# Redistribution of transpose copies, residual-norm steps and low-part splits across engines in the trunk kernel

A Trainium2 kernel in raw Bass, reviewed for correctness before it was run.

## The reference

~~~python
import jax, jax.numpy as jnp
from jax import lax
import numpy as np
D_MODEL = 1024
BATCH = 1
SEQ = 512
DEPTH = 1
CHUNK = 128
A_HEADS = 4
A_HEAD_DIM = 128
A_WIDTH = A_HEADS * A_HEAD_DIM
POOL_WINDOWS = (2, 4, 8, 16)
B_GROUP_DIM = 128
B_WIDTH = len(POOL_WINDOWS) * B_GROUP_DIM
C_WIDTH = 512
CONV_WIDTH = 3
N_BRANCH = 3
IN_SPLIT_SIZES = (A_WIDTH, A_WIDTH, B_WIDTH, C_WIDTH, C_WIDTH, C_WIDTH, N_BRANCH * D_MODEL)
IN_COLS = sum(IN_SPLIT_SIZES)
_FF_RAW = -(-8 * D_MODEL // 3)
D_FF = -(-_FF_RAW // 256) * 256
N_MOD = 6
EPS = 1e-6
kernel_name = "hybrid_gmlp_pool_conv_gated_trunk"
def rmsnorm(x, g):
    xf = x.astype(jnp.float32)
    xf = xf * lax.rsqrt(jnp.mean(xf * xf, axis=-1, keepdims=True) + EPS)
    return xf.astype(x.dtype) * g
def layernorm(x, g, b):
    xf = x.astype(jnp.float32)
    mu = jnp.mean(xf, axis=-1, keepdims=True)
    var = jnp.mean(jnp.square(xf - mu), axis=-1, keepdims=True)
    return ((xf - mu) * lax.rsqrt(var + EPS)).astype(x.dtype) * g + b
def modulate(h, shift, scale):
    return h * (1.0 + scale[:, None, :]) + shift[:, None, :]
def split_cols(z):
    parts, off = [], 0
    for n in IN_SPLIT_SIZES:
        parts.append(z[..., off:off + n])
        off += n
    return parts
def gmlp_branch(u, v, ln_g, ln_b, w_s, b_s):
    bsz, seq, _ = v.shape
    v = layernorm(v, ln_g, ln_b)
    vc = v.reshape(bsz, seq // CHUNK, CHUNK, A_HEADS, A_HEAD_DIM)
    mask = jnp.tril(jnp.ones((CHUNK, CHUNK), dtype=w_s.dtype))
    w = w_s * mask[None]
    s = jnp.einsum('hts,bnshd->bnthd', w, vc) + jnp.transpose(b_s)[None, None, :, :, None]
    return u * s.reshape(bsz, seq, A_WIDTH)
def pool_branch(xb, pool_w, pool_scale):
    bsz, seq, _ = xb.shape
    xf = xb.astype(jnp.float32)
    cs = jnp.pad(jnp.cumsum(xf, axis=1), ((0, 0), (1, 0), (0, 0)))
    pos = jnp.arange(seq)
    outs = []
    for g, win in enumerate(POOL_WINDOWS):
        sl = slice(g * B_GROUP_DIM, (g + 1) * B_GROUP_DIM)
        csg = cs[..., sl]
        lag = jnp.pad(csg, ((0, 0), (win - 1, 0), (0, 0)))[:, :seq]
        cnt = jnp.minimum(pos + 1, win).astype(jnp.float32)[None, :, None]
        outs.append((csg[:, 1:] - lag) / cnt - xf[..., sl])
    p = jnp.stack(outs, axis=2).astype(xb.dtype)
    y = jnp.einsum('bsgc,gcd->bsgd', p, pool_w).reshape(bsz, seq, B_WIDTH)
    return y * pool_scale
def conv_branch(bg, cg, h, conv_w):
    seq = h.shape[1]
    z = cg * h
    zp = jnp.pad(z, ((0, 0), (CONV_WIDTH - 1, 0), (0, 0)))
    y = conv_w[0] * zp[:, 0:seq]
    for k in range(1, CONV_WIDTH):
        y = y + conv_w[k] * zp[:, k:k + seq]
    return bg * y
def setup_inputs(seed: int = 0) -> dict:
    key = jax.random.key(seed)
    ks = jax.random.split(key, 24)
    f32 = jnp.float32
    nrm = lambda k, shape, scale: (jax.random.normal(k, shape, f32) * scale).astype(f32)
    L, D = DEPTH, D_MODEL
    return {
        "x": nrm(ks[0], (BATCH, SEQ, D), 1.0),
        "c": nrm(ks[1], (BATCH, D), 1.0),
        "w_mod": nrm(ks[2], (L, D, N_MOD * D), 0.5 * D ** -0.5),
        "b_mod": nrm(ks[3], (L, N_MOD * D), 0.02),
        "g_mix": 1.0 + nrm(ks[4], (L, D), 0.05),
        "w_in": nrm(ks[5], (L, D, IN_COLS), D ** -0.5),
        "gm_ln_g": 1.0 + nrm(ks[6], (L, A_WIDTH), 0.05),
        "gm_ln_b": nrm(ks[7], (L, A_WIDTH), 0.02),
        "gm_w_s": nrm(ks[8], (L, A_HEADS, CHUNK, CHUNK), CHUNK ** -0.5),
        "gm_b_s": 1.0 + nrm(ks[9], (L, A_HEADS, CHUNK), 0.05),
        "w_pa": nrm(ks[10], (L, A_WIDTH, D), A_WIDTH ** -0.5),
        "pool_w": nrm(ks[11], (L, len(POOL_WINDOWS), B_GROUP_DIM, B_GROUP_DIM), B_GROUP_DIM ** -0.5),
        "pool_scale": 1.0 + nrm(ks[12], (L, B_WIDTH), 0.1),
        "w_pb": nrm(ks[13], (L, B_WIDTH, D), B_WIDTH ** -0.5),
        "conv_w": nrm(ks[14], (L, CONV_WIDTH, C_WIDTH), CONV_WIDTH ** -0.5),
        "w_pc": nrm(ks[15], (L, C_WIDTH, D), C_WIDTH ** -0.5),
        "w_o": nrm(ks[16], (L, D, D), D ** -0.5),
        "g_ffn": 1.0 + nrm(ks[17], (L, D), 0.05),
        "w_13": nrm(ks[18], (L, D, 2 * D_FF), D ** -0.5),
        "w_2": nrm(ks[19], (L, D_FF, D), D_FF ** -0.5),
        "g_final": 1.0 + nrm(ks[20], (D,), 0.05),
    }
def reference(x, c, w_mod, b_mod, g_mix, w_in, gm_ln_g, gm_ln_b, gm_w_s, gm_b_s, w_pa,
              pool_w, pool_scale, w_pb, conv_w, w_pc, w_o, g_ffn, w_13, w_2, g_final):
    bsz, seq, d = x.shape
    c_act = jax.nn.silu(c)
    for l in range(DEPTH):
        mod = (c_act @ w_mod[l] + b_mod[l]).reshape(bsz, N_MOD, d)
        shift1, scale1, gate1 = mod[:, 0], mod[:, 1], mod[:, 2]
        shift2, scale2, gate2 = mod[:, 3], mod[:, 4], mod[:, 5]
        h = modulate(rmsnorm(x, g_mix[l]), shift1, scale1)
        z = h @ w_in[l]
        u_a, v_a, x_b, bg_c, cg_c, h_c, gate_logits = split_cols(z)
        y_a = gmlp_branch(jax.nn.gelu(u_a), jax.nn.gelu(v_a), gm_ln_g[l], gm_ln_b[l],
                          gm_w_s[l], gm_b_s[l]) @ w_pa[l]
        y_b = pool_branch(x_b, pool_w[l], pool_scale[l]) @ w_pb[l]
        y_c = conv_branch(bg_c, cg_c, h_c, conv_w[l]) @ w_pc[l]
        g = jax.nn.sigmoid(gate_logits).reshape(bsz, seq, N_BRANCH, d)
        merged = g[:, :, 0] * y_a + g[:, :, 1] * y_b + g[:, :, 2] * y_c
        x = x + gate1[:, None, :] * (merged @ w_o[l])
        h = modulate(rmsnorm(x, g_ffn[l]), shift2, scale2)
        ab = h @ w_13[l]
        a, b = ab[..., :D_FF], ab[..., D_FF:]
        x = x + gate2[:, None, :] * ((jax.nn.silu(a) * b) @ w_2[l])
    return rmsnorm(x, g_final)
_drawn_inputs = setup_inputs
def setup_inputs(seed=0):
    import zlib
    import numpy as np
    out = dict(_drawn_inputs(seed))
    spreads = {}
    factors = {'gm_ln_g': 8.0, 'gm_ln_b': 42.775, 'gm_b_s': 8.0, 'pool_scale': 3.924, 'g_ffn': 4.259}
    for name, (base, spread) in spreads.items():
        noise = np.random.default_rng([zlib.crc32(name.encode()), seed]).standard_normal(out[name].shape)
        drawn = base * np.exp(spread * noise) if base else spread * noise
        out[name] = __import__('jax').numpy.asarray(drawn.astype(out[name].dtype))
    for name, factor in factors.items():
        out[name] = (out[name] * factor).astype(out[name].dtype)
    return out
~~~

## The kernel before

This version passed the check below.

Parts that the change does not touch are left out, as marked.

~~~python
import concourse.bass as bass
from concourse import mybir
from contextlib import ExitStack
fp32 = mybir.dt.float32
fp32r = mybir.dt.float32r
ALU = mybir.AluOpType
ACT = mybir.ActivationFunctionType
P = 128
D = 1024
SEQ = 512
TT = SEQ // P
KD = D // P
HEADS = 4
WIDTH = 512
KW = WIDTH // P
WINDOWS = (2, 4, 8, 16)
DFF = 2816
KF = DFF // P
EPS = 1e-6
RING = 4
SLOT = 1024
BIG = 3 * KW * P
PAD = 16
COL_U, COL_V, COL_XB, COL_BG, COL_CG, COL_HC, COL_GATE = 0, 512, 1024, 1536, 2048, 2560, 3072
N_A = 0
N_U0 = N_A + KD
N_XB = N_U0 + 1
N_CONV = N_XB + 4
N_C = N_CONV + 12
N_WO = N_C + 4 * KD
N_UP = N_WO + KD
N_DOWN = N_UP + 2 * KF
N_END = N_DOWN + KF
AHEAD = 2
V_C, V_GMIX, V_GFFN, V_PSC, V_CONV, V_LNG, V_LNB, V_END = 0, 8, 16, 24, 28, 40, 44, 48
YA, YB, YC, MERGED = 0, 4, 8, 12
# ... lines 37 to 39 left out
def build(nc, x, c, w_mod, b_mod, g_mix, w_in, gm_ln_g, gm_ln_b, gm_w_s, gm_b_s, w_pa, pool_w,
          pool_scale, w_pb, conv_w, w_pc, w_o, g_ffn, w_13, w_2, g_final, out):
    ctx = ExitStack()
    with ctx:
        def sb(name, shape, dt=fp32):
            return ctx.enter_context(nc.sbuf_tensor(name, shape, dt))
        def sem(name):
            return ctx.enter_context(nc.semaphore(name))
        x_tok = sb("x_tok", [P, TT, D])
        raw_w = sb("raw_w", [P, BIG + 3 * SLOT])
        w_hi = sb("w_hi", [P, BIG + 3 * SLOT], fp32r)
# ... lines 51 to 90 left out
        c_rows = pads[0:KD, 1, PAD:PAD + P]
        flat_x = x_tok[:, :, :].rearrange("p t d -> p (t d)")
        v_tok = [flat_x[:, i * 512:(i + 1) * 512] for i in range(4)]
        u_gelu = [flat_x[:, 2048 + i * 512:2048 + (i + 1) * 512] for i in range(4)]
        sig = [flat_x[:, i * 512:(i + 1) * 512] for i in range(3)]
        merge = [flat_x[:, 1536 + i * 512:1536 + (i + 1) * 512] for i in range(2)]
        ps = [ctx.enter_context(nc.psum_tensor(f"bank{i}", [P, 512], fp32)) for i in range(8)]
# ... lines 98 to 117 left out
        s_xn = sem("x_normed")
        s_xt = sem("x_transposed")
        s_xta = sem("x_transposed_copied_act")
        s_xtd = sem("x_transposed_copied_dve")
        s_acc = sem("mod_accumulated")
        s_red = sem("mod_reduced")
# ... lines 124 to 163 left out
        s_h2d = sem("h2_read_dve")
        s_h2hi = sem("h2_hi_ready")
        s_h2lo = sem("h2_lo_ready")
        s_a = sem("silu_ready")
        s_g = sem("hidden_ready")
# ... lines 169 to 188 left out
        def mod_slot(i):
            return mod_w[:, i * 2048:(i + 1) * 2048].rearrange("p (k m n) -> p k m n", k=KD, m=2)
        def tile_low(engine, t):
            engine.tensor_tensor(h_lo[:, :, t * P:(t + 1) * P], h2_tmp.rearrange("p (k s) -> p k s", k=KD),
                                 h_hi[:, :, t * P:(t + 1) * P].bitcast(fp32), ALU.subtract).then_inc(s_h2lo, 1)
        block = ctx.enter_context(nc.Block())
        @block.sync
        def _(sp):
# ... lines 197 to 222 left out
            for t in range(TT):
                sp.dma_start(x_tok[:, t, :], x[t * P:(t + 1) * P, :]).then_inc(s_x[t], 16)
            load_mod_w(0, 0, 0, 0, KD // 2)
            for dst, src in ((V_GMIX, g_mix), (V_GFFN, g_ffn), (V_PSC, pool_scale), (V_CONV, conv_w),
# ... lines 227 to 294 left out
            for t in range(TT):
                sp.dma_start(x_tok[:, t, :], x[t * P:(t + 1) * P, :]).then_inc(s_x[t], 16)
            for k in range(6, KD):
                load_rows(N_WO + k, w_o, k)
# ... lines 299 to 306 left out
            for t in range(TT):
                for q in range(2):
# ... lines 309 to 312 left out
                    sp.dma_start(out[t * P:(t + 1) * P, q * 512:(q + 1) * 512],
                                 x_tok[:, t, q * 512:(q + 1) * 512]).then_inc(s_out, 16)
            sp.wait_ge(s_out, 16 * 2 * TT)
        @block.gpsimd
        def _(pool):
            nc.gpsimd.memset(mod_b[:, :, :], 0.0).then_inc(s_zero, 1)
            nc.gpsimd.memset(ident[:, :], 0.0).then_inc(s_zero, 1)
            pool.wait_ge(s_zero, 2)
            nc.gpsimd.affine_select(out=ident[:, :], in_=ident[:, :], compare_op=ALU.not_equal, fill=1.0,
                                    base=0, pattern=[[-1, P]], channel_multiplier=1).then_inc(s_const, 1)
            nc.gpsimd.memset(half[:, :], -0.5)
            nc.gpsimd.memset(ones[:, :], 1.0)
            nc.gpsimd.memset(pads[:, :, 0:PAD], 0.0)
            for i in range(PAD):
                last = nc.gpsimd.memset(recip[:, i:i + 1], 1.0 / (i + 1))
            last.then_inc(s_const, 1)
            pool.wait_ge(s_const, 2)
            steps = 0
            def inverse_root(i, t, width, source, scale):
                nonlocal steps
                nc.gpsimd.tensor_scalar(ms[:, i, t:t + width], source, scale, EPS, ALU.mult, ALU.add)\
                    .then_inc(s_ms, 1)
                steps += 1
                pool.wait_ge(s_ms, steps)
                return nc.gpsimd.tensor_tensor(rstd[:, i, t:t + width], ms[:, i, t:t + width],
                                               half[:, t:t + width], ALU.pow)
            for t in range(TT):
                pool.wait_ge(s_ssq, t + 1)
                inverse_root(0, t, 1, ssq[:, 0, t:t + 1], 1.0 / D).then_inc(s_rstd, 1)
            def h_low(k):
                pool.wait_ge(s_hhi, k + 1)
                nc.gpsimd.tensor_tensor(h_lo[:, k, :], tmp[:, (k % 2) * 512:(k % 2 + 1) * 512],
                                        h_hi[:, k, :].bitcast(fp32), ALU.subtract).then_inc(s_hlo, 1)
            for n in range(N_U0 + 1):
                if n >= 1:
                    h_low(n - 1)
                width = 896 if n < N_U0 else SLOT
                pool.wait_ge(s_whi, n + 1)
                nc.gpsimd.tensor_tensor(lo(n, width), raw(n, width), hi(n, width).bitcast(fp32),
                                        ALU.subtract).then_inc(s_wlo, 1)
            pool.wait_ge(s_small, 48)
            nc.gpsimd.affine_select(out=ws_raw.rearrange("p (h s) -> p h s", h=HEADS),
                                    in_=ws_raw.rearrange("p (h s) -> p h s", h=HEADS),
                                    compare_op=ALU.is_ge, fill=0.0, base=0,
                                    pattern=[[0, HEADS], [-1, P]], channel_multiplier=1).then_inc(s_mask, 1)
            pool.wait_ge(s_mv, TT)
            inverse_root(1, 0, TT, mv[:, :, 1], 1.0).then_inc(s_lnr, 1)
            def last_root(i, first):
                nonlocal steps
                t = TT - 1
                pool.wait_ge(s_ssq, first)
                nc.gpsimd.tensor_scalar(ssq[:, i, t:t + 1], ssq_last[:, 2 * i:2 * i + 1], 1.0 / D, EPS,
                                        ALU.mult, ALU.add).then_inc(s_ms, 1)
                steps += 1
                pool.wait_ge(s_ms, steps)
                pool.wait_ge(s_ssq, first + 1)
                nc.gpsimd.tensor_scalar(ms[:, i + 1, t:t + 1], ssq_last[:, 2 * i + 1:2 * i + 2], 1.0 / D,
                                        ssq[:, i, t:t + 1], ALU.mult, ALU.add).then_inc(s_ms, 1)
                steps += 1
                pool.wait_ge(s_ms, steps)
                nc.gpsimd.tensor_tensor(rstd[:, i + 1, t:t + 1], ms[:, i + 1, t:t + 1], half[:, t:t + 1],
                                        ALU.pow).then_inc(s_rstd, 1)
            for i, base in ((1, TT), (2, 2 * TT + 1)):
                for t in range(TT - 1):
                    pool.wait_ge(s_ssq, base + t + 1)
                    inverse_root(i + 1, t, 1, ssq[:, i, t:t + 1], 1.0 / D).then_inc(s_rstd, 1)
                    if i == 1 and t == 1:
                        pool.wait_ge(s_h2hi, 1)
                        tile_low(nc.gpsimd, 0)
                last_root(i, base + TT)
        @block.scalar
        def _(act):
            def split_hi(n, it=None, step=RING, width=SLOT):
                big = n >= N_C + 3 and n <= N_WO - 1 and (n - N_C) % 4 == 3
                s = n % RING
                before = 16 * (n // RING + 1)
                each = 16
                if s == 0:
                    first = (N_C + 3) // RING
                    extra = min(max(n // RING + 1 - first, 0), KD) * 32
                    before += extra
                    if it is not None and big:
                        each = 48
                act.wait_ge(s_raw[s], before if it is None else it * each + before)
                if n >= RING:
                    act.wait_ge(s_used, n - 3 if it is None else it * step + (n - 3))
                nc.scalar.activation(hi(n, width), raw(n, width), ACT.Copy).then_inc(s_whi, 1)
            act.dma_start(c_rows, c.rearrange("o (k p) -> (o k) p", p=P)).then_inc(s_cl, 16)
            act.wait_ge(s_vecsb, 1)
            nc.scalar.activation(c_act[:, :], vec[:, V_C:V_C + KD], ACT.Silu).then_inc(s_c, 1)
            def square(t, i):
                if t >= 1:
                    act.wait_ge(s_ssq, t)
                nc.scalar.activation(tmp[:, :], x_tok[:, t, :], ACT.Square,
                                     accum_out=ssq[:, i, t:t + 1]).then_inc(s_ssq, 1)
            def x_copy(t):
                act.wait_ge(s_xt, 2 * t + 1)
                nc.scalar.activation(x_tok[:, t, 0:512], ps[2 * (t % 3)][:, :], ACT.Copy).then_inc(s_xta, 1)
            for t in range(TT):
                act.wait_ge(s_x[t], 16)
                square(t, 0)
            x_copy(0)
            x_copy(1)
            split_hi(0, width=896)
            x_copy(2)
            x_copy(3)
            def h_block(k):
                act.wait_ge(s_ab, k + 1)
                act.wait_ge(s_xtd, TT)
                act.wait_ge(s_xta, TT)
                if k >= 2:
                    act.wait_ge(s_hlo, k - 1)
                buf = tmp[:, (k % 2) * 512:(k % 2 + 1) * 512]
                nc.scalar.activation(buf.rearrange("p (t s) -> p t s", t=TT), x_tok[:, :, k * P:(k + 1) * P],
                                     ACT.Identity, bias=b1[:, k:k + 1], scale=a1[:, k:k + 1]).then_inc(s_h, 1)
                act.wait_ge(s_h, k + 1)
                nc.scalar.activation(h_hi[:, k, :], buf, ACT.Copy).then_inc(s_hhi, 1)
            h_block(0)
            split_hi(1, width=896)
            for k in range(KD - 1):
                split_hi(k + 2, width=896 if k + 2 < KD else SLOT)
                h_block(k + 1)
            split_hi(N_U0 + 1)
            split_hi(N_U0 + 2)
            for t in range(TT):
                act.wait_ge(s_first, t + 1)
                nc.scalar.activation(v_tok[t], ps[t][:, :], ACT.Gelu_apprx_tanh).then_inc(s_vg, 1)
            for i in range(1, HEADS):
                if i < HEADS - 1:
                    act.wait_ge(s_first, TT + i)
                else:
                    act.wait_ge(s_used, KD)
                nc.scalar.activation(u_gelu[i], ps[3 + i][:, :], ACT.Gelu_apprx_tanh).then_inc(s_ug, 1)
            act.wait_ge(s_used, N_U0 + 1)
            nc.scalar.activation(u_gelu[0], ps[7][:, :], ACT.Gelu_apprx_tanh).then_inc(s_ug, 1)
            def xb_copy(g):
                act.wait_ge(s_used, N_XB + g + 1)
                if g >= 1:
                    act.wait_ge(s_p, g)
                nc.scalar.activation(pads[:, 0, PAD:PAD + SEQ], ps[g][:, :], ACT.Copy).then_inc(s_xb, 1)
            def yb_hi(g):
                act.wait_ge(s_pm, g + 1)
                nc.scalar.activation(act_hi[:, YB + g, :], ps[7][:, :], ACT.Copy,
                                     scale=vec[:, V_PSC + g:V_PSC + g + 1]).then_inc(s_ybhi, 1)
            def cg_copy(cc):
                act.wait_ge(s_used, N_CONV + 3 * cc + 1)
                if cc >= 1:
                    act.wait_ge(s_z, cc)
                nc.scalar.activation(cg_sb, ps[3 * cc % 6][:, :], ACT.Copy).then_inc(s_cg, 1)
            def ya_hi(h):
                act.wait_ge(s_ya, h + 1)
                nc.scalar.activation(act_hi[:, YA + h, :], pads[:, 2, PAD:PAD + SEQ], ACT.Copy).then_inc(s_yahi, 1)
            def yc_hi(cc):
                act.wait_ge(s_yc, cc + 1)
                nc.scalar.activation(act_hi[:, YC + cc, :], yc_sb, ACT.Copy).then_inc(s_ychi, 1)
            todo = {0: [(xb_copy, 0)], 1: [(xb_copy, 1)], 2: [(xb_copy, 2), (yb_hi, 0)],
                    3: [(xb_copy, 3), (yb_hi, 1)], 4: [(cg_copy, 0), (ya_hi, 0)], 5: [(yb_hi, 2)],
# ... lines 470 to 476 left out
            def gate_copy(row, pair, j):
                act.wait_ge(s_red, 2 * j + (KD + pair + 1))
                nc.scalar.activation(gate_row[row][:, bass.ds(j * P, P)], ps[4][:, 0:P], ACT.Copy)\
                    .then_inc(s_row, 1)
            with act.Fori(0, KD) as j:
# ... lines 482 to 490 left out
                act.wait_ge(s_m, j + 1)
                nc.scalar.activation(act_hi[:, bass.ds(j + MERGED, 1), :], merge[0], ACT.Copy).then_inc(s_mhi, 1)
                gate_copy(1, 1, j)
            for n in range(N_WO + AHEAD, N_UP):
                split_hi(n)
            def square1(t):
                act.wait_ge(s_x1, t + 1)
                if t >= 2:
                    act.wait_ge(s_x1t, 2 * (t - 1))
                nc.scalar.activation(x1n[t % 2], x_tok[:, t, :], ACT.Square,
                                     accum_out=ssq[:, 1, t:t + 1]).then_inc(s_ssq, 1)
            def square1_last(q):
                act.wait_ge(s_x1, TT + q)
                act.wait_ge(s_x1t, 2 * (TT - 2))
                nc.scalar.activation(x1n[1][:, q * 512:(q + 1) * 512], x_tok[:, TT - 1, q * 512:(q + 1) * 512],
                                     ACT.Square, accum_out=ssq_last[:, 2 + q:3 + q]).then_inc(s_ssq, 1)
            def h2_part(t):
                act.wait_ge(s_x1t, 2 * t + 1)
                if t >= 1:
                    act.wait_ge(s_h2lo, t)
                for k in range(4):
                    last = nc.scalar.activation(h2_tmp[:, k * P:(k + 1) * P], ps[2 * t][:, k * P:(k + 1) * P],
                                                ACT.Identity, bias=cols2[:, 0, k:k + 1], scale=a2[:, k:k + 1])
                last.then_inc(s_h2a, 1)
            def h2_high(t):
                act.wait_ge(s_h2a, t + 1)
                act.wait_ge(s_h2d, t + 1)
                nc.scalar.activation(h_hi[:, :, t * P:(t + 1) * P], h2_tmp.rearrange("p (k s) -> p k s", k=KD),
                                     ACT.Copy).then_inc(s_h2hi, 1)
            square1(0)
            h2_part(0)
            square1(1)
            h2_high(0)
            h2_part(1)
            h2_high(1)
            split_hi(N_UP)
            square1(2)
            split_hi(N_UP + 1)
            split_hi(N_UP + 2)
            square1_last(0)
            h2_part(2)
            square1_last(1)
            split_hi(N_UP + 3)
            h2_high(2)
            h2_part(3)
            h2_high(3)
            def silu(f, it=None):
                act.wait_ge(s_used, N_UP + 2 * f + 1 if it is None else it * 4 + (N_UP + 2 * f + 1))
                if it is not None:
                    act.wait_ge(s_g, it * 2 + (f - 1))
                nc.scalar.activation(pads[:, f, 0:512], ps[2 * f][:, :], ACT.Silu).then_inc(s_a, 1)
            def hidden_hi(f, it=None):
                act.wait_ge(s_g, f + 1 if it is None else it * 2 + (f + 1))
                at = f if it is None else bass.ds(it * 2 + f, 1)
                nc.scalar.activation(act_hi[:, at, :], tmp[:, f * 512:(f + 1) * 512], ACT.Copy).then_inc(s_ghi, 1)
            silu(0)
            split_hi(N_UP + 4)
            hidden_hi(0)
            split_hi(N_UP + 5)
            silu(1)
            hidden_hi(1)
            with act.Fori(1, KF // 2) as i:
                for f in range(2):
                    n = N_UP + 2 * f
                    split_hi(n + AHEAD, it=i)
# ... lines 556 to 560 left out
            for t in range(TT - 1):
                act.wait_ge(s_x2, t + 1)
                if t >= 1:
                    act.wait_ge(s_ssq, 2 * TT + 1 + t)
                nc.scalar.activation(pads[:, 0:2, 0:512], x_tok[:, t, :].rearrange("p (a b) -> p a b", a=2),
                                     ACT.Square, accum_out=ssq[:, 2, t:t + 1]).then_inc(s_ssq, 1)
            act.wait_ge(s_ssq, 3 * TT)
            for q in range(2):
                act.wait_ge(s_x2, TT + q)
                nc.scalar.activation(pads[:, q, 0:512], x_tok[:, TT - 1, q * 512:(q + 1) * 512],
                                     ACT.Square, accum_out=ssq_last[:, 4 + q:5 + q]).then_inc(s_ssq, 1)
            act.wait_ge(s_xg, 2)
            act.wait_ge(s_rstd, 3 * TT)
            nc.scalar.activation(x_tok[:, TT - 1, 512:D], tmp[:, 512:D], ACT.Copy,
                                 scale=rstd[:, 3, TT - 1:TT]).then_inc(s_ol, 1)
        @block.vector
        def _(dve):
            part = {"first": 0, "each": 0, "it": None, "steps": 0}
            def link(ins, meanwhile=None):
                part["steps"] += 1
                ins.then_inc(s_dve, 1)
                if meanwhile:
                    meanwhile()
                n = part["first"] + part["steps"]
                dve.wait_ge(s_dve, n if part["it"] is None else part["it"] * part["each"] + n)
# ... lines 586 to 590 left out
            nc.vector.tensor_copy(vec[:, 0:KD], ps[6][:, 0:KD]).then_inc(s_vecsb, 1)
            def x_copy(t):
                dve.wait_ge(s_xt, 2 * t + 2)
                nc.vector.tensor_copy(x_tok[:, t, 512:1024], ps[2 * (t % 3) + 1][:, :]).then_inc(s_xtd, 1)
            def x_norm(t):
                dve.wait_ge(s_rstd, t + 1)
                nc.vector.tensor_scalar(x_tok[:, t, :], x_tok[:, t, :], rstd[:, 0, t:t + 1], None, ALU.mult)\
                    .then_inc(s_xn, 1)
            def mod_pair(v, buf, i, it=None, landed=None, landed2=None, meanwhile=None):
                dve.wait_ge(s_mod[i], landed)
                if it is not None or v >= 2:
                    dve.wait_ge(s_red, v - 1 if it is None else it * 2 + (v - 1))
                acc = mod_acc[:, i, :]
                piece = mod_w[:, buf * 2048:(buf + 1) * 2048].rearrange("p (k n) -> p k n", k=KD)
                for k in range(KD):
                    if k == KD // 2 and landed2 is not None:
                        dve.wait_ge(s_mod2[i], landed2)
                    ins = nc.vector.scalar_tensor_tensor(out=acc, in0=piece[:, k, :], scalar=c_act[:, k:k + 1],
                                                         in1=acc if k else mod_b[:, i, :],
                                                         op0=ALU.mult, op1=ALU.add)
                    if k < KD - 1:
                        link(ins, (meanwhile or {}).get(k))
                ins.then_inc(s_acc, 1)
            def columns1(k):
                dve.wait_ge(s_red, k + 1)
                nc.vector.tensor_copy(b1[:, k:k + 1], ps[7][:, 0:1])
                nc.vector.scalar_tensor_tensor(out=a1[:, k:k + 1], in0=ps[7][:, 1:2], scalar=1.0,
                                               in1=vec[:, V_GMIX + k:V_GMIX + k + 1],
                                               op0=ALU.add, op1=ALU.mult).then_inc(s_ab, 1)
            dve.wait_ge(s_c, 1)
            def first_tiles():
                for t in range(3):
                    x_norm(t)
                    if t >= 1:
                        x_copy(t - 1)
            mod_pair(0, 0, 0, landed=48, landed2=32, meanwhile={3: first_tiles, 5: lambda: x_norm(3)})
            dve.wait_ge(s_vect, 2)
            nc.vector.tensor_copy(vec[:, KD:V_END], ps[6][:, KD:V_END]).then_inc(s_vecsb, 1)
            x_copy(2)
            dve.wait_ge(s_vecsb, 2)
            columns1(0)
            x_copy(3)
            for v in range(1, KD):
                mod_pair(v, v % 2, v % 2, landed=48 * (v // 2 + 1), landed2=32 * (v // 2 + 1),
                         meanwhile={2: lambda: columns1(v - 1)} if v >= 2 else None)
            columns1(KD - 1)
            dve.wait_ge(s_wlo, N_U0 + 1)
            split_lo(N_U0 + 1)
            split_lo(N_U0 + 2)
            for t in range(TT):
                dve.wait_ge(s_vg, t + 1)
                link(nc.vector.bn_stats(stats[:, t, :], v_tok[t]))
                nc.vector.bn_aggr(mv[:, t, :], stats[:, t, :]).then_inc(s_mv, 1)
            def v_norm():
                dve.wait_ge(s_lnr, 1)
                for t in range(TT):
                    nc.vector.tensor_scalar(v_tok[t], v_tok[t], mv[:, t, 0:1], rstd[:, 1, t:t + 1],
                                            ALU.subtract, ALU.mult).then_inc(s_vn, 1)
            def pool(g):
                win = WINDOWS[g]
                dve.wait_ge(s_xb, g + 1)
                src = 0
                for lev in range(g + 1):
                    lag = 1 << lev
                    dst = 1 + lev % 2
# ... lines 656 to 713 left out
            def conv_gate(cc):
# ... lines 715 to 717 left out
                nc.vector.tensor_tensor(act_lo[:, YC + cc, :], yc_sb, act_hi[:, YC + cc, :].bitcast(fp32),
                                        ALU.subtract).then_inc(s_yclo, 1)
            todo = {0: [(v_norm,), (pool, 0)], 1: [(pool, 1), (ws_copy,)], 2: [(pool, 2), (bias_rows,), (yb_low, 0)],
                    3: [(pool, 3), (yb_low, 1)], 4: [(gating, 0)], 5: [(conv, 0), (yb_low, 2)],
                    6: [(conv_gate, 0), (gating, 1)], 7: [(yb_low, 3)], 8: [(conv, 1), (gating, 2)],
                    9: [(conv_gate, 1)], 10: [(gating, 3)], 11: [(conv, 2)], 12: [(conv_gate, 2)],
# ... lines 724 to 730 left out
            with dve.Fori(0, KD) as j:
                part.update(it=j, each=links, steps=0)
                split_lo(N_C + AHEAD, it=j)
                mod_pair(KD, 0, 0, it=j, landed=j * 48 + 48 * (KD // 2 + 1))
                split_lo(N_C + 1 + AHEAD, it=j, width=BIG)
                split_lo(N_C + 2 + AHEAD, it=j)
                mod_pair(KD + 1, 0, 1, it=j, landed=j * 48 + 48 * (KD // 2 + 1))
                split_lo(N_C + 3 + AHEAD, it=j)
                dve.wait_ge(s_red, j * 2 + (KD + 1))
# ... lines 740 to 765 left out
            def residual(t, done, used, row, ready):
# ... lines 767 to 772 left out
                for q in range(2):
                    cols = slice(q * 512, (q + 1) * 512)
                    if t == TT - 1 and q == 1:
                        dve.wait_ge(s_used, used)
                    ins = nc.vector.tensor_tensor(tmp[:, cols], ps[2 * t + q][:, :], row[:, cols], ALU.mult)
                    if t == TT - 1:
                        link(ins)
                        nc.vector.tensor_tensor(x_tok[:, t, cols], x_tok[:, t, cols], tmp[:, cols], ALU.add)\
                            .then_inc(ready, 1)
                if t < TT - 1:
                    link(ins)
                    nc.vector.tensor_tensor(x_tok[:, t, :], x_tok[:, t, :], tmp[:, :], ALU.add).then_inc(ready, 1)
            def x1_tile(t):
                if t == 0:
                    dve.wait_ge(s_row, 2 * KD)
                dve.wait_ge(s_x[t], 32)
                residual(t, s_wo, N_UP, gate_row[0], s_x1)
            def x1_norm(t):
                dve.wait_ge(s_rstd, TT + t + 1)
                nc.vector.tensor_scalar(x1n[t % 2], x_tok[:, t, :], rstd[:, 2, t:t + 1], None, ALU.mult)\
                    .then_inc(s_x1n, 1)
            def h2_part(t):
                dve.wait_ge(s_x1t, 2 * t + 2)
                if t >= 1:
                    dve.wait_ge(s_h2lo, t)
                for k in range(4, KD):
                    last = nc.vector.tensor_scalar(h2_tmp[:, k * P:(k + 1) * P],
                                                   ps[2 * t + 1][:, (k - 4) * P:(k - 3) * P],
                                                   a2[:, k:k + 1], cols2[:, 0, k:k + 1], ALU.mult, ALU.add)
                last.then_inc(s_h2d, 1)
            def h2_low(t):
                dve.wait_ge(s_h2hi, t + 1)
                tile_low(nc.vector, t)
            x1_tile(0)
            x1_norm(0)
            x1_tile(1)
            h2_part(0)
            x1_norm(1)
            h2_part(1)
            x1_tile(2)
            h2_low(1)
            split_lo(N_UP)
            x1_norm(2)
            split_lo(N_UP + 1)
            x1_tile(3)
            split_lo(N_UP + 2)
            h2_part(2)
            x1_norm(3)
            split_lo(N_UP + 3)
            h2_low(2)
            h2_part(3)
            h2_low(3)
            def hidden(f, it=None):
                dve.wait_ge(s_used, N_UP + 2 * f + 2 if it is None else it * 4 + (N_UP + 2 * f + 2))
                dve.wait_ge(s_a, f + 1 if it is None else it * 2 + (f + 1))
                nc.vector.tensor_tensor(tmp[:, f * 512:(f + 1) * 512], ps[2 * f + 1][:, :], pads[:, f, 0:512],
                                        ALU.mult).then_inc(s_g, 1)
            def hidden_low(f, it=None):
                dve.wait_ge(s_ghi, f + 1 if it is None else it * 2 + (f + 1))
                at = slice(f, f + 1) if it is None else bass.ds(it * 2 + f, 1)
                nc.vector.tensor_tensor(act_lo[:, at, :], tmp[:, f * 512:(f + 1) * 512],
                                        act_hi[:, at, :].bitcast(fp32), ALU.subtract).then_inc(s_glo, 1)
            split_lo(N_UP + 4)
            hidden(0)
            hidden_low(0)
            split_lo(N_UP + 5)
            hidden(1)
            hidden_low(1)
            with dve.Fori(1, KF // 2) as i:
                for f in range(2):
                    n = N_UP + 2 * f
                    split_lo(n + AHEAD, it=i)
                    split_lo(n + 1 + AHEAD, it=i)
# ... lines 846 to 850 left out
            def out_tile(t):
                dve.wait_ge(s_rstd, 2 * TT + t + 1)
                for q in range(2):
                    part_x = x_tok[:, t, q * 512:(q + 1) * 512]
                    nc.vector.scalar_tensor_tensor(out=part_x, in0=part_x, scalar=rstd[:, 3, t:t + 1],
                                                   in1=gfin_row[:, q * 512:(q + 1) * 512],
# ... lines 857 to 862 left out
            for q in range(2):
                cols = slice(q * 512, (q + 1) * 512)
                nc.vector.tensor_tensor(tmp[:, cols], x_tok[:, TT - 1, cols], gfin_row[:, cols], ALU.mult)\
                    .then_inc(s_xg, 1)
            dve.wait_ge(s_xg, 1)
            dve.wait_ge(s_rstd, 3 * TT)
            nc.vector.tensor_scalar(x_tok[:, TT - 1, 0:512], tmp[:, 0:512], rstd[:, 3, TT - 1:TT], None, ALU.mult)\
                .then_inc(s_o, 1)
        @block.tensor
        def _(pe):
# ... lines 873 to 892 left out
            def column(dst, bias, m):
                return nc.tensor.matmul(dst, mod_acc[:, bias, m * P:(m + 1) * P], ones[:, 0:1],
                                        start=True, stop=True)
            def row(dst, bias, m):
                return nc.tensor.matmul(dst, ones[:, :], mod_acc[:, bias, m * P:(m + 1) * P],
                                        start=True, stop=True)
            def reduce1(k):
                pe.wait_ge(s_acc, k + 1)
                if k >= 1:
                    pe.wait_ge(s_ab, k)
                column(ps[7][:, 0:1], k % 2, 0)
                column(ps[7][:, 1:2], k % 2, 1).then_inc(s_red, 1)
            pe.wait_ge(s_const, 2)
            pe.wait_ge(s_cl, 16)
            nc.tensor.transpose(ps[6][:, 0:KD], c_rows, ident[0:KD, 0:KD]).then_inc(s_vect, 1)
            for t in range(TT):
                if t == TT - 1:
                    pe.wait_ge(s_vec, 6 * 16)
                    pe.wait_ge(s_vecsb, 1)
                    nc.tensor.transpose(ps[6][:, KD:V_END], rows[0:V_END - KD, :],
                                        ident[0:V_END - KD, 0:V_END - KD]).then_inc(s_vect, 1)
                pe.wait_ge(s_xn, t + 1)
                if t == 3:
                    pe.wait_ge(s_xta, 1)
                    pe.wait_ge(s_xtd, 1)
                for q in range(2):
                    for i in range(4):
                        k = 4 * q + i
                        last = nc.tensor.transpose(ps[2 * (t % 3) + q][:, i * P:(i + 1) * P],
                                                   x_tok[:, t, k * P:(k + 1) * P], ident[:, :])
                    last.then_inc(s_xt, 1)
            reduce1(0)
            pe.wait_ge(s_vecsb, 2)
            pe.wait_ge(s_xta, TT)
            pe.wait_ge(s_xtd, TT)
            V0 = COL_V - P
            def product(k, i):
                if i < TT:
                    return (h_hi[:, k, i * P:(i + 1) * P], h_lo[:, k, i * P:(i + 1) * P]), \
                        weights(k, V0, 512)
                return weights(k, (i - 4) * P), hT(k)
            for k in range(KD):
                pe.wait_ge(s_whi, k + 1)
                pe.wait_ge(s_hhi, k + 1)
                if k < KD - 1:
                    for i in range(7):
                        w, m = product(k, i)
                        nc.tensor.matmul(ps[i][:, :], w[0], m[0], start=k == 0, stop=False)
                    pe.wait_ge(s_wlo, k + 1)
                    for i in range(7):
                        if i == 3:
                            reduce1(k + 1)
                        w, m = product(k, i)
                        nc.tensor.matmul(ps[i][:, :], w[1] if i >= TT else w[0], m[0] if i >= TT else m[1],
                                         start=False, stop=False)
                    pe.wait_ge(s_hlo, k + 1)
                    for i in range(7):
                        w, m = product(k, i)
# ... lines 951 to 1040 left out
            for k in range(4):
                slab_ready(N_WO + k)
                pe.wait_ge(s_mlo, k + 1)
                for t in (0, 3, 2, 1):
                    if k == 0 and t == 0:
                        pe.wait_ge(s_sig, 3 * KD)
                    if k == 0 and t == 1:
                        pe.wait_ge(s_ab, 3 * KD)
                    if k == 0 and t == 2:
                        pe.wait_ge(s_row, 2 * KD)
                    if k == 0 and t == 3:
                        pe.wait_ge(s_y, 3 * KD)
                    last = token_product(N_WO + k, MERGED + k, t, k == 0, False)
                last.then_inc(s_used, 1)
            def x1_transpose(t):
                pe.wait_ge(s_x1n, t + 1)
                for q in range(2):
                    for i in range(4):
                        k = 4 * q + i
                        last = nc.tensor.transpose(ps[2 * t + q][:, i * P:(i + 1) * P],
                                                   x1n[t % 2][:, k * P:(k + 1) * P], ident[:, :])
                    last.then_inc(s_x1t, 1)
            for t in range(TT):
                for k in range(4, KD):
                    if t == 0:
                        slab_ready(N_WO + k)
                        pe.wait_ge(s_mlo, k + 1)
                    last = token_product(N_WO + k, MERGED + k, t, False, k == KD - 1)
                    if t == TT - 1:
                        last.then_inc(s_used, 1)
                if t < TT - 1:
                    last.then_inc(s_wo, 1)
                if t in (1, 2):
                    x1_transpose(t - 1)
            pe.wait_ge(s_h2lo, 2)
            for i in range(4):
                project(N_UP + i, i, a=0, b=2 * P, used=False)
                if i in (0, 2):
                    x1_transpose(TT - 2 + i // 2)
            pe.wait_ge(s_h2lo, TT)
            for i in range(4):
                project(N_UP + i, i, a=2 * P, b=SEQ)
            with pe.Fori(1, KF // 2) as i:
                for f in range(2):
                    pe.wait_ge(s_a, i * 2 + (f - 1))
                    project(N_UP + 2 * f, 2 * f, it=i)
                    pe.wait_ge(s_g, i * 2 + (f - 1))
                    project(N_UP + 2 * f + 1, 2 * f + 1, it=i)
            for k in range(KF - 4):
                slab_ready(N_DOWN + k)
                for t in (2, 3, 0, 1):
                    if k == 0 and t == 0:
                        pe.wait_ge(s_a, KF)
                        pe.wait_ge(s_g, KF)
                    pe.wait_ge(s_glo, k + 1)
                    last = token_product(N_DOWN + k, k, t, k == 0, False)
                last.then_inc(s_used, 1)
            for t in range(TT - 1):
                for k in range(KF - 4, KF):
                    if t == 0:
                        slab_ready(N_DOWN + k)
                        pe.wait_ge(s_glo, k + 1)
# ... lines 1103 to 1113 left out
_INS = ["x", "c", "w_mod", "b_mod", "g_mix", "w_in", "gm_ln_g", "gm_ln_b", "gm_w_s", "gm_b_s", "w_pa",
        "pool_w", "pool_scale", "w_pb", "conv_w", "w_pc", "w_o", "g_ffn", "w_13", "w_2", "g_final"]
_SQUEEZE = {"x", "w_mod", "w_in", "gm_w_s", "gm_b_s", "w_pa", "pool_w", "w_pb", "conv_w", "w_pc", "w_o",
            "w_13", "w_2"}
def kernel(**inputs):
# ... lines 1119 to 1123 left out
    for name in _INS:
# ... lines 1125 to 1128 left out
        args.append(nc.dram_tensor(f"in_{name}", a.shape, mybir.dt.from_np(a.dtype), kind="ExternalInput").ap())
    out = nc.dram_tensor("out", (SEQ, D), fp32, kind="ExternalOutput").ap()
# ... lines 1131 to 1134 left out
~~~

## The change

The change rebalances two latency-bound stretches. At the start, ACT copies both halves of transposed x tiles 0 and 1, so DVE is left with only the upper halves of tiles 2 and 3 and can run its four normalisations sooner. Before the FFN, GpSimd computes the low part of h2 for tiles 0 and 1. The x1 transposes move to points inside and closer to the surrounding matmuls, and ACT's last squares and DVE's last norm are issued earlier, so PE waits less.

~~~diff
--- before.py
+++ after.py
@@ -376,10 +376,11 @@
                 for t in range(TT - 1):
                     pool.wait_ge(s_ssq, base + t + 1)
                     inverse_root(i + 1, t, 1, ssq[:, i, t:t + 1], 1.0 / D).then_inc(s_rstd, 1)
                     if i == 1 and t == 1:
-                        pool.wait_ge(s_h2hi, 1)
-                        tile_low(nc.gpsimd, 0)
+                        for m in range(2):
+                            pool.wait_ge(s_h2hi, m + 1)
+                            tile_low(nc.gpsimd, m)
                 last_root(i, base + TT)
         @block.scalar
         def _(act):
             def split_hi(n, it=None, step=RING, width=SLOT):
@@ -404,23 +405,25 @@
                 if t >= 1:
                     act.wait_ge(s_ssq, t)
                 nc.scalar.activation(tmp[:, :], x_tok[:, t, :], ACT.Square,
                                      accum_out=ssq[:, i, t:t + 1]).then_inc(s_ssq, 1)
-            def x_copy(t):
-                act.wait_ge(s_xt, 2 * t + 1)
-                nc.scalar.activation(x_tok[:, t, 0:512], ps[2 * (t % 3)][:, :], ACT.Copy).then_inc(s_xta, 1)
+            def x_copy(t, q):
+                act.wait_ge(s_xt, 2 * t + q + 1)
+                nc.scalar.activation(x_tok[:, t, q * 512:(q + 1) * 512], ps[2 * (t % 3) + q][:, :], ACT.Copy)\
+                    .then_inc(s_xta, 1)
             for t in range(TT):
                 act.wait_ge(s_x[t], 16)
                 square(t, 0)
-            x_copy(0)
-            x_copy(1)
+            for t in range(2):
+                for q in range(2):
+                    x_copy(t, q)
             split_hi(0, width=896)
-            x_copy(2)
-            x_copy(3)
+            x_copy(2, 0)
+            x_copy(3, 0)
             def h_block(k):
                 act.wait_ge(s_ab, k + 1)
-                act.wait_ge(s_xtd, TT)
-                act.wait_ge(s_xta, TT)
+                act.wait_ge(s_xtd, 2)
+                act.wait_ge(s_xta, 6)
                 if k >= 2:
                     act.wait_ge(s_hlo, k - 1)
                 buf = tmp[:, (k % 2) * 512:(k % 2 + 1) * 512]
                 nc.scalar.activation(buf.rearrange("p (t s) -> p t s", t=TT), x_tok[:, :, k * P:(k + 1) * P],
@@ -527,10 +530,10 @@
             square1(2)
             split_hi(N_UP + 1)
             split_hi(N_UP + 2)
             square1_last(0)
+            square1_last(1)
             h2_part(2)
-            square1_last(1)
             split_hi(N_UP + 3)
             h2_high(2)
             h2_part(3)
             h2_high(3)
@@ -620,17 +623,15 @@
             dve.wait_ge(s_c, 1)
             def first_tiles():
                 for t in range(3):
                     x_norm(t)
-                    if t >= 1:
-                        x_copy(t - 1)
-            mod_pair(0, 0, 0, landed=48, landed2=32, meanwhile={3: first_tiles, 5: lambda: x_norm(3)})
+            mod_pair(0, 0, 0, landed=48, landed2=32,
+                     meanwhile={3: first_tiles, 4: lambda: x_norm(3), 5: lambda: x_copy(2)})
             dve.wait_ge(s_vect, 2)
             nc.vector.tensor_copy(vec[:, KD:V_END], ps[6][:, KD:V_END]).then_inc(s_vecsb, 1)
-            x_copy(2)
+            x_copy(3)
             dve.wait_ge(s_vecsb, 2)
             columns1(0)
-            x_copy(3)
             for v in range(1, KD):
                 mod_pair(v, v % 2, v % 2, landed=48 * (v // 2 + 1), landed2=32 * (v // 2 + 1),
                          meanwhile={2: lambda: columns1(v - 1)} if v >= 2 else None)
             columns1(KD - 1)
@@ -809,17 +810,17 @@
             h2_part(0)
             x1_norm(1)
             h2_part(1)
             x1_tile(2)
-            h2_low(1)
             split_lo(N_UP)
             x1_norm(2)
             split_lo(N_UP + 1)
             x1_tile(3)
             split_lo(N_UP + 2)
+            x1_norm(3)
             h2_part(2)
-            x1_norm(3)
             split_lo(N_UP + 3)
+            dve.wait_ge(s_h2lo, 2)
             h2_low(2)
             h2_part(3)
             h2_low(3)
             def hidden(f, it=None):
@@ -912,20 +913,19 @@
                     nc.tensor.transpose(ps[6][:, KD:V_END], rows[0:V_END - KD, :],
                                         ident[0:V_END - KD, 0:V_END - KD]).then_inc(s_vect, 1)
                 pe.wait_ge(s_xn, t + 1)
                 if t == 3:
-                    pe.wait_ge(s_xta, 1)
-                    pe.wait_ge(s_xtd, 1)
+                    pe.wait_ge(s_xta, 2)
                 for q in range(2):
                     for i in range(4):
                         k = 4 * q + i
                         last = nc.tensor.transpose(ps[2 * (t % 3) + q][:, i * P:(i + 1) * P],
                                                    x_tok[:, t, k * P:(k + 1) * P], ident[:, :])
                     last.then_inc(s_xt, 1)
             reduce1(0)
             pe.wait_ge(s_vecsb, 2)
-            pe.wait_ge(s_xta, TT)
-            pe.wait_ge(s_xtd, TT)
+            pe.wait_ge(s_xta, 6)
+            pe.wait_ge(s_xtd, 2)
             V0 = COL_V - P
             def product(k, i):
                 if i < TT:
                     return (h_hi[:, k, i * P:(i + 1) * P], h_lo[:, k, i * P:(i + 1) * P]), \
@@ -1064,20 +1064,22 @@
                 for k in range(4, KD):
                     if t == 0:
                         slab_ready(N_WO + k)
                         pe.wait_ge(s_mlo, k + 1)
+                    if t == 2 and k == KD - 1:
+                        x1_transpose(1)
                     last = token_product(N_WO + k, MERGED + k, t, False, k == KD - 1)
                     if t == TT - 1:
                         last.then_inc(s_used, 1)
+                    if t == 2 and k == 4:
+                        x1_transpose(0)
                 if t < TT - 1:
                     last.then_inc(s_wo, 1)
-                if t in (1, 2):
-                    x1_transpose(t - 1)
             pe.wait_ge(s_h2lo, 2)
             for i in range(4):
                 project(N_UP + i, i, a=0, b=2 * P, used=False)
-                if i in (0, 2):
-                    x1_transpose(TT - 2 + i // 2)
+                if i < 2:
+                    x1_transpose(TT - 2 + i)
             pe.wait_ge(s_h2lo, TT)
             for i in range(4):
                 project(N_UP + i, i, a=2 * P, b=SEQ)
             with pe.Fori(1, KF // 2) as i:
~~~

## The check

The check is the build for the chip, then a run in the instruction-level simulator with its race detector on. The run must end, and the outputs must be finite and agree with the reference within bounds. The ways it can end:

A. it passes
B. a data race: two accesses to the same memory (SBUF, PSUM or DRAM) that nothing orders, a PSUM bank conflict among them
C. a semaphore race: a wait that different increments can meet, or an increment or clear that is not ordered with a wait and can change what the wait sees
D. deadlock or hang: instructions wait on each other for ever, whether the build finds the cycle, the simulator stops, or the run times out
E. NaN or inf turns up in an output or on the way
F. wrong values: finite, but they differ from the reference by more than the check allows
G. a read of memory that was never written or still holds another tile's data, or an access out of bounds
H. the build refuses the kernel: no space, an operand or instruction that the hardware rules do not allow, or a check of the builder such as low-precision accumulation
I. the chip stops the program with an error

## The review, before the run

**Start: copy counts.** ACT now runs `x_copy` for (0,0), (0,1), (1,0), (1,1), (2,0) and (3,0), so `s_xta` ends at 6. DVE runs `x_copy(2)` and `x_copy(3)`, so `s_xtd` ends at 2. Every visible wait matches: `h_block` and PE both use 6 and 2. Each semaphore has one incrementing engine. A hidden wait still asking for `s_xtd >= TT` would hang, but all visible consumers were updated.

**Start: banks.**
- Tile 3 reuses banks 0 and 1. PE waits `s_xta, 2`, which means ACT has finished (0,0) and (0,1), the only readers of those banks. Dropping the `s_xtd` wait is therefore right.
- Tiles 1 and 2 use banks 2–3 and 4–5, which PE rewrites only after the 6 and 2 waits.
- ACT reads `ps[4]` and `ps[0]` while DVE reads `ps[5]` and `ps[1]`, so no bank is shared.
- The in-place write to `x_tok[:, t, q*512:...]` follows `s_xt >= 2t+q+1`, after PE has read that half.

**Start: progress.**
- DVE's `x_copy(2)` at k=5 needs `s_xt >= 6`, hence `s_xn >= 3`, which was issued at k=3.
- `x_copy(3)` needs `s_xn` 4 (k=4), the vec transpose and `s_xta` 2. None of these waits on later DVE work.
- `columns1(0)` still follows the `s_vecsb, 2` wait.
- The `meanwhile` keys 3, 4 and 5 are all below `KD - 1`, so each one runs.

**x1 transposes inside the t=2 products.** Tile 2 accumulates in banks 4 and 5. `x1_transpose(0)` and `x1_transpose(1)` write banks 0–1 and 2–3, so the open groups keep their bits; the Trainium skill's PSUM page limits a first-matmul clear to its own bank. The `last` inside `x1_transpose` is local, so `s_wo` still rides on the k=7 product.

**Deadlock there.**
- `x1_transpose(0)` needs `x1_norm(0)`, which needs `s_wo` 1, `s_ssq` 5 and `s_rstd` 5.
- `x1_transpose(1)` needs `x1_norm(1)`. Before it, DVE runs `x1_tile(1)` (`s_wo` 2, set before the t=2 loop) and `h2_part(0)` (`s_x1t` 2, set after k=4).
- ACT's `square1(1)` follows `h2_part(0)`, and Pool issues `s_rstd` 6 before either `tile_low`. Nothing waits for the unfinished k=7 product.

**Pool's second low part.** This deserves the least trust, because Pool holds back tile 2's root until `s_h2hi` reaches 2.
- That value needs ACT and DVE `h2_part(1)`, which need `s_x1t` 3 and 4 and `s_h2lo` 1.
- Both `h2_part(1)` calls precede `x1_tile(2)` and `square1(2)` in their streams, so there is no cycle.
- `h2_tmp` is rewritten by `h2_part(2)` only after `s_h2lo >= 2`, after Pool's read.
- Pool sees DVE's half of `h2_tmp` through `s_h2d`, then ACT's `s_h2hi`.

**`s_h2lo` ownership.** Pool makes 1 and 2; DVE makes 3 and 4. DVE waits for 2 in `h2_part(2)` and again before `h2_low(2)`, so neither engine's increment can stand in for the other's.

**Tail.**
- ACT: `square1_last(0)`, `square1_last(1)`, then `h2_part(2)`. DVE: `x1_tile(3)`, `split_lo(N_UP+2)`, `x1_norm(3)`, then `h2_part(2)`.
- `x1_norm(3)` needs `s_rstd` 8, which needs `s_ssq` 9. ACT now gives that before waiting for tile 2's transpose, so the two swaps agree.
- `split_hi(N_UP+2)` precedes both squares, and its `s_used` need is met by the t=3 products.
- PE's `project(N_UP)` and `project(N_UP+1)` need `s_wlo` up to `N_UP+2`, supplied before `x1_norm(3)`.
- `project(N_UP+3)` needs `split_lo(N_UP+3)`, which follows `h2_part(2)`. That waits on `x1_transpose(2)`, already issued.
- Projections use banks 0–3, free once `s_h2lo` is 2; the late transposes use banks 4–7, after both residual reads.
- `x1n[1]` is free once `s_x1t` is 4; `square1_last` waits for that, and `x1_norm(3)` follows through `s_rstd`. `x1n[0]` is guarded by `s_x1t` 2.
- The two squares write disjoint halves of `x1n[1]` and disjoint `ssq_last` columns.

**Numerics and shapes.** Same copies and same subtraction with the same access patterns; GpSimd already ran this operation on SBUF for tile 0. No new operand form or PSUM operand reaches GpSimd.

Chances: A 0.91, B 0.03, C 0.015, D 0.025, E 0.003, F 0.01, G 0.003, H 0.002, I 0.002.
Forecast: A.

## The result

The version passed the check.

## Which parts matter

Each of these was run through the same check:

- the change without its part at lines 819 to 917 (from `h2_part(2)`) of the kernel before: failed with a data race ("PsumBankConflict: PSUM bank conflict (core 0): PE WRITE(bank1) and the earlier Activation READ(bank1) both use PSUM bank 1, partitions 0-31, and nothing orders them: the earlier instruction is Activation instruction #8 and engine PE is only synchronized with Activation instructions through #7. Two engines may not access one 2048-byte PSUM bank within the same 32-partition quadrant at the same time, reads included and whether or not their bytes overlap (here partitions 0-127 on Activation and 0-127 on PE): the bank is one single-ported RAM per partition a")

## Why

**Banks 0 and 1 at tile 3.** This is the place a run decides. Tile t is transposed into banks `2 * (t % 3)` and the next one, so tile 3 overwrites banks 0 and 1. In the kernel before, bank 0 was read by ACT and bank 1 by DVE, and PE waited for one increment from each: `pe.wait_ge(s_xta, 1)` and `pe.wait_ge(s_xtd, 1)`. Now ACT reads both banks, in `x_copy(0, 0)` and `x_copy(0, 1)`, and the new line `pe.wait_ge(s_xta, 2)` covers both reads.

Without the part at lines 819 to 917, PE keeps the old pair of waits. Then `s_xta` 1 vouches only for the read of bank 0. The `s_xtd` wait has lost its meaning, since DVE's first increment now comes from `x_copy(2)`, which reads bank 5. The tool reports the result: "PE WRITE(bank1) and the earlier Activation READ(bank1)", with PE "only synchronized with Activation instructions through #7". Counting ACT's `dma_start`, the Silu and four squares as 1 to 6 makes `x_copy(0, 0)` 7 and `x_copy(0, 1)` 8. That fits, though the tool's counting rule is not printed.

**Totals after the move.** ACT makes six increments of `s_xta` (tiles 0 and 1 twice, tiles 2 and 3 once), and DVE makes two of `s_xtd`. `h_block` and PE both ask for 6 and 2. Leaving either at `TT` would be wrong in opposite ways: `s_xtd` would never reach 4, and `s_xta` 4 would not cover the last two ACT copies (not run).

**x1 transposes inside the tile 2 loop.** Tile 2 accumulates in banks 4 and 5, while `x1_transpose(0)` and `x1_transpose(1)` write banks 0 to 3, so open sums are not touched. Each waits on `pe.wait_ge(s_x1n, t + 1)`, and that norm follows DVE's residual read of the same banks. Progress holds because tile 1's `s_wo` increment precedes the tile 2 loop, and `x1_transpose(0)` at k = 4 precedes the wait for `x1_norm(1)`. Moving `x1_transpose(2)` into that loop should hang, because its norm needs tile 2's finished product (not run).

**Two low parts on GpSimd.** Pool waits for `s_h2hi` 1, subtracts, then waits for 2 and subtracts again, before turning to tile 2's root. Tile 1's `h2_part` on ACT and DVE needs `s_x1t` 3 and 4 and `s_h2lo` 1; none of these needs tile 2's root. `h2_tmp` is refilled for tile 2 only after `s_h2lo` reaches 2. DVE's `h2_low(1)` is gone, so the total stays four: two from Pool, then two from DVE. The added `dve.wait_ge(s_h2lo, 2)` repeats what `h2_part(2)` already waited for, so on the printed code it adds no ordering (its removal alone was not run).

**Norm of tile 3.** Both streams move together: ACT issues `square1_last(1)` before `h2_part(2)`, and DVE issues `x1_norm(3)` before its own. That norm needs `s_ssq` 9 through `s_rstd` 8, and ACT supplies it without waiting for tile 2's transpose.

**What stays open.** The run without a part stopped at the bank 1 conflict. It says nothing about the DVE reordering near `h2_part(2)`, which lies in the same part. Some of `residual` and the middle of PE's stream are among the lines left out. The other places rest on the printed code and on the whole version passing.

## On a chip

The pass gives values and ordering in the simulator; it does not show that the rebalance is faster. The Trainium skill's GPSIMD page puts two-input elementwise work there at about twice VectorE's time, so the second low part on GpSimd could cost time that only a chip profile would show; nothing printed above is a chip run.

## The review in hindsight

The forecast was right. The deciding step was "PE waits `s_xta, 2`, which means ACT has finished (0,0) and (0,1), the only readers of those banks. Dropping the `s_xtd` wait is therefore right." It recounted the readers of each bank after the move instead of trusting the old pair of waits. The run with the old waits failed at bank 1, as that reasoning implies.

It gave the least trust to Pool's second low part. No run tested that place alone, so this is neither borne out nor refuted; the one wait whose change a run shows to be needed is the tile 3 wait.

One small looseness: it presents DVE's second wait for `s_h2lo` 2 as part of what keeps the two engines' increments apart, although the wait inside `h2_part(2)` already does that. This does not affect the verdict.

## What to carry to other kernels

When a PSUM read moves from one engine to another, list again who reads each bank and recompute the wait of the next writer, both the semaphore and the count. A wait left as it was can still be met and yet cover a different access: here the old `s_xta` and `s_xtd` waits left ACT's read of bank 1 unordered against PE's write. Reads count as much as writes, since the PSUM page of the Trainium skill reports an error for any two engines on one bank and quadrant at once.
